# A change to a kernel

A Trainium2 kernel in Tile for eight cores. Each change is traced through the code before it is run; then its result is given, and at the end why.

## The inputs

From the reference program:

~~~python
D_MODEL = 1024
BATCH = 1
SEQ = 1024
DEPTH = 1
DEC_BATCH = 1
DEC_SEQ = 256
PAST_LEN = 128
DN_HEADS = 4
DN_DK = 128
DN_DV = 128
DN_QK = DN_HEADS * DN_DK
DN_V = DN_HEADS * DN_DV
DN_CHUNK = 64
CONV_K = 5
DN_CONV_CH = 2 * DN_QK + DN_V
SG_GROUPS = 4
SG_GROUP_DIM = 128
SG_WIDTH = SG_GROUPS * SG_GROUP_DIM
SG_CHUNK = 128
N_MEM = 256
XA_HEADS = 4
XA_HEAD_DIM = D_MODEL // XA_HEADS
D_FF = ((8 * D_MODEL + 3 * 256 - 1) // (3 * 256)) * 256
N_IN = DN_CONV_CH + 4 * DN_HEADS + DN_V + 2 * SG_WIDTH + 2 * D_MODEL
EPS = 1e-6
kernel_name = 'hybrid_deltanet_gmlp_memxattn_encoder'
_drawn_inputs = setup_float32
def setup_float32(seed: int = 0) -> dict:
    key = jax.random.key(0)
    ks = iter(jax.random.split(key, 48))
    f32 = jnp.float32
    nrm = lambda shape, fan: jax.random.normal(next(ks), shape, f32) * (fan ** -0.5)
    gain = lambda shape: 1.0 + 0.02 * jax.random.normal(next(ks), shape, f32)
    small = lambda shape: 0.02 * jax.random.normal(next(ks), shape, f32)
    nl = DEPTH
    a_log = jnp.log(jax.random.uniform(next(ks), (nl, 2, DN_HEADS), f32, 1.0, 16.0))
    dt = jnp.exp(jax.random.uniform(next(ks), (nl, 2, DN_HEADS), f32, np.log(1e-3), np.log(1e-1)))
    dt_bias = dt + jnp.log(-jnp.expm1(-dt))
    return {
        'x_prompt': jax.random.normal(next(ks), (BATCH, SEQ, D_MODEL), f32),
        'x_sample': jax.random.normal(next(ks), (DEC_BATCH, DEC_SEQ, D_MODEL), f32),
        'mem_prompt': jax.random.normal(next(ks), (BATCH, N_MEM, D_MODEL), f32),
        'mem_sample': jax.random.normal(next(ks), (DEC_BATCH, N_MEM, D_MODEL), f32),
        'norm_mix_w': gain((nl, D_MODEL)),
        'w_in': nrm((nl, D_MODEL, N_IN), D_MODEL),
        'conv_w': nrm((nl, CONV_K, DN_CONV_CH), CONV_K),
        'dn_a_log': a_log,
        'dn_dt_bias': dt_bias,
        'dn_norm_w': gain((nl, DN_DV)),
        'w_up_a': nrm((nl, DN_V, D_MODEL), DN_V),
        'sg_ln_w': gain((nl, SG_WIDTH)),
        'sg_ln_b': small((nl, SG_WIDTH)),
        'sg_w': nrm((nl, SG_GROUPS, SG_CHUNK, SG_CHUNK), SG_CHUNK),
        'sg_b': small((nl, SG_GROUPS, SG_CHUNK)),
        'w_up_b': nrm((nl, SG_WIDTH, D_MODEL), SG_WIDTH),
        'w_out': nrm((nl, D_MODEL, D_MODEL), D_MODEL),
        'norm_xa_w': gain((nl, D_MODEL)),
        'norm_mem_w': gain((nl, D_MODEL)),
        'xa_w_q': nrm((nl, D_MODEL, D_MODEL), D_MODEL),
        'xa_w_kv': nrm((nl, D_MODEL, 2 * D_MODEL), D_MODEL),
        'xa_w_o': nrm((nl, D_MODEL, D_MODEL), D_MODEL),
        'norm_ffn_w': gain((nl, D_MODEL)),
        'ffn_w_gate_up': nrm((nl, D_MODEL, 2 * D_FF), D_MODEL),
        'ffn_w_down': nrm((nl, D_FF, D_MODEL), D_FF),
        'final_norm_w': gain((D_MODEL,)),
    }
def setup_float32(seed=0):
    import zlib
    import numpy as np
    out = dict(_drawn_inputs(seed))
    spreads = {}
    factors = {'norm_mix_w': 3.59,
     'dn_norm_w': 7.843,
     'sg_ln_w': 7.599,
     'sg_ln_b': 8.0,
     'sg_b': 8.0,
     'norm_xa_w': 8.0,
     'norm_mem_w': 8.0,
     'norm_ffn_w': 15.284,
     'final_norm_w': 7.883}
    for name, (base, spread) in spreads.items():
        noise = np.random.default_rng([zlib.crc32(name.encode()), seed]).standard_normal(out[name].shape)
        drawn = base * np.exp(spread * noise) if base else spread * noise
        out[name] = __import__('jax').numpy.asarray(drawn.astype(out[name].dtype))
    for name, factor in factors.items():
        out[name] = (out[name] * factor).astype(out[name].dtype)
    return out
def setup_inputs():
    return {k: jnp.asarray(v).astype(jnp.bfloat16) for k, v in setup_float32(0).items()}
~~~

## The kernel

This version passes the check below. Parts that the changes do not touch are left out, as marked.

~~~python
import numpy as np
import ml_dtypes
import concourse.bass as bass
from concourse import mybir
from concourse.replica_groups import get_cc_xor_peer_info
BF = mybir.dt.bfloat16
F16 = mybir.dt.float16
F32 = mybir.dt.float32
AF = mybir.ActivationFunctionType
OP = mybir.AluOpType
AX = mybir.AxisListType
EPS = 1e-6
GROUP = [list(range(8))]
DBG = None
WB = 8
NP = 6
def input_shard_spec():
    return {}
def _tables():
    i = np.arange(128)
    p, t = i[:, None], i[None, :]
    blk = lambda s: (p // s) == (t // s)
# ... lines 23 to 48 left out
        m[36:38] = c > 0
        m[38:40] = c < 7
        cf[c, :, 4] = m
    return c16.astype(np.float16), cb.astype(ml_dtypes.bfloat16), cf
def kernel(tc, ins, outs):
    nc = tc.nc
    V, A, G, PE, SY = nc.vector, nc.scalar, nc.gpsimd, nc.tensor, nc.sync
    c16d, cbd, cfd = _tables()
    c16d = nc.inline_tensor(c16d, name="tab16")
    cbd = nc.inline_tensor(cbd, name="tabbf")
    cfd = nc.inline_tensor(cfd, name="tabf")
    pid = nc.partition_id()
    def dump(name, ap):
        if DBG is not None:
            d = nc.dram_tensor("dbg_" + name, list(ap.shape), ap.dtype)
            DBG[name] = "dbg_" + name
            SY.dma_start(out=d[tuple(slice(None) for _ in ap.shape)], in_=ap)
    with tc.sbuf_pool(name="per", bufs=1) as per, tc.sbuf_pool(name="wst", bufs=WB) as wst, tc.sbuf_pool(
        name="tmp", bufs=2
    ) as tmp, tc.tile_pool(name="ps", bufs=8, space=bass.MemoryType.PSUM) as pp:
        share = {}
        for grp in (
            ("diag", "kva", "ya"),
            ("PTX", "snd", "act"),
            ("hP", "knE", "h3"),
            ("hX", "DT", "prT"),
            ("hR", "kg", "h3r"),
            ("hc", "P1T", "qx"),
            ("xC", "pr"),
            ("cv", "QE", "mg"),
            ("PU", "xr"),
            ("ER", "xw"),
            ("X2", "ox"),
            ("QT", "sq"),
            ("rec", "ysa"),
            ("M0", "osq"),
            ("N0", "o16"),
            ("qsq", "og"),
            ("ktok", "yt0"),
            ("vn", "yt1"),
            ("ksq", "yt2"),
            ("hT", "h2"),
            ("dg", "st"),
        ):
            for n_ in grp:
                share[n_] = "s_" + grp[0]
        def ptile(shape, dt, name):
            return per.tile(shape, dt, name=name, tag=share.get(name, name))
        def ps(shape, dt=F32, name="ps"):
            return pp.tile(shape, dt, name=name, tag="ps", bufs=NP)
        def pf(shape, dt=F32, name="pf"):
            return pp.tile(shape, dt, name=name, tag="pf", bufs=8 - NP)
        win = ins["w_in"][0].rearrange("(k p) n -> p k n", p=128)
        eps = ptile([128, 1], F32, name="eps")
        V.memset(eps[:], EPS)
        warm = ptile([128, 1], F32, name="warm")
        A.activation(warm[:], eps[:], AF.Exp)
        xP = ptile([128, 1024], BF, name="xP")
        xX = ptile([40, 1024], BF, name="xX")
        xC = ptile([128, 1024], BF, name="xC")
        xp, xs = ins["x_prompt"], ins["x_sample"]
        zz = ptile([128, 128], BF, name="zz")
        V.memset(zz[:], 0.0)
        vA = ptile([128, 128], BF, name="vA")
        V.memset(vA[:], 0.0)
        vec = ptile([128, 128], BF, name="vec")
        V.memset(vec[:], 0.0)
        c16 = ptile([128, 12, 128], F16, name="c16")
        cb = ptile([128, 8, 128], BF, name="cb")
        cf = ptile([128, 6], F32, name="cf")
        SY.dma_start(out=xP[:], in_=xp[0, bass.ds(pid * 128, 128), :])
        A.dma_start(out=xX[32:34, :], in_=xp[0, bass.ds(((pid + 7) % 8) * 128 + 126, 2), :])
        SY.dma_start(out=xX[0:32, :], in_=xs[0, bass.ds(pid * 32, 32), :])
        A.dma_start(out=xX[34:36, :], in_=xp[0, bass.ds(((pid + 1) % 8) * 128, 2), :])
        SY.dma_start(out=xX[36:38, :], in_=xs[0, bass.ds(((pid + 7) % 8) * 32 + 30, 2), :])
        G.dma_start(out=cf[:], in_=cfd[bass.ds(pid, 1), :, :].rearrange("o p c -> (o p) c"))
        SY.dma_start(out=xX[38:40, :], in_=xs[0, bass.ds(((pid + 1) % 8) * 32, 2), :])
        G.dma_start(out=cb[:, 0, :], in_=cbd[:, 0, :])
        A.dma_start(out=vA[0:8, :], in_=ins["norm_mix_w"][0].rearrange("(k p) -> k p", p=128))
        SY.dma_start(out=c16[:, 0, :], in_=c16d[:, 0, :])
        A.dma_start(out=vA[40:100, :], in_=ins["conv_w"][0].rearrange("i (k p) -> (i k) p", p=128))
        wab = ptile([128, 8, 16], BF, name="wab")
        alt = ptile([128, 2, 8], BF, name="alt")
        A.dma_start(out=wab[:], in_=win[:, :, 1536:1552])
        G.dma_start(out=alt[:, 0, :], in_=ins["dn_a_log"][0].rearrange("a b -> (a b)").partition_broadcast(128))
        G.dma_start(out=alt[:, 1, :], in_=ins["dn_dt_bias"][0].rearrange("a b -> (a b)").partition_broadcast(128))
        def late_loads():
            SY.dma_start(out=c16[:, 1:12, :], in_=c16d[:, 1:12, :])
            SY.dma_start(out=cb[:, 1:8, :], in_=cbd[:, 1:8, :])
            for n, k in enumerate(("norm_xa_w", "norm_ffn_w", "norm_mem_w", "final_norm_w")):
                src = ins[k][:] if k == "final_norm_w" else ins[k][0]
                SY.dma_start(out=vec[n * 8 : n * 8 + 8, :], in_=src.rearrange("(k p) -> k p", p=128))
            SY.dma_start(out=vec[32:33, :], in_=ins["dn_norm_w"][:, :])
        prev = []
        hold = {}
        def after(d, name):
            tc.add_manual_dep(
                d.ins,
                hold[name].ins.name,
                mybir.DependencyInfo(mybir.DependencyClass.Sync, mybir.DependencyReason.DATA),
                reason="exchange",
            )
        def stream(t, parts, wait=None):
            for dst, src in parts:
                d = SY.dma_start(out=dst, in_=src)
                if wait:
                    after(d, wait)
                prev.append(d.ins)
                if len(prev) > 2:
                    tc.add_manual_dep(
# ... lines 159 to 164 left out
        def slot(name, shape):
            return wst.tile(shape, BF, name=name, tag="w")
        def chunk(name, shape, src, wait=None):
            t = slot(name, shape)
            return stream(t, [(t[:], src)], wait)
        w_qkv = [chunk("wqkv%d" % j, [128, 8, 512], win[:, :, 512 * j : 512 * j + 512]) for j in (1, 2, 0)]
        w_qkv = [w_qkv[2], w_qkv[0], w_qkv[1]]
# ... lines 172 to 174 left out
        w_ga = [chunk("w_ga%d" % j, [128, 8, 512], win[:, :, 3088 + 512 * j : 3600 + 512 * j]) for j in range(2)]
        w_gb = [chunk("w_gb%d" % j, [128, 8, 512], win[:, :, 4112 + 512 * j : 4624 + 512 * j]) for j in range(2)]
        memx = slot("memx", [128, 4, 1024])
        stream(
# ... lines 179 to 188 left out
        w_u = chunk("w_u", [128, 8, 512], win[:, :, 2064:2576])
        w_v = chunk("w_v", [128, 8, 512], win[:, :, 2576:3088])
        wsl = ptile([128, 4, 128], BF, name="wsl")
        SY.dma_start(out=wsl[:], in_=ins["sg_w"][0].rearrange("g t s -> t g s"))
        wslS = ptile([128, 128], BF, name="wslS")
        for g in range(4):
            SY.dma_start(out=wslS[32 * g : 32 * g + 32, :], in_=ins["sg_w"][0, g, bass.ds((pid % 4) * 32, 32), :])
        lnwb = ptile([128, 2, 512], BF, name="lnwb")
        SY.dma_start(out=lnwb[:, 0, :], in_=ins["sg_ln_w"][0].partition_broadcast(128))
        SY.dma_start(out=lnwb[:, 1, :], in_=ins["sg_ln_b"][0].partition_broadcast(128))
        sgb = ptile([1, 4, 128], BF, name="sgb")
        SY.dma_start(out=sgb[:], in_=ins["sg_b"][:, :, :])
# ... lines 201 to 210 left out
        V.memset(nhalf[:, 1:2], 0.5)
        def rsqrt(out, in_, scale):
            G.tensor_scalar(out=out, in0=in_, scalar1=scale, scalar2=EPS, op0=OP.mult, op1=OP.add)
            G.tensor_tensor(out=out, in0=out, in1=nhalf[: out.shape[0], 0:1].to_broadcast(list(out.shape)), op=OP.pow)
        ET = mybir.EngineType
        with tc.manual_schedule(engines={ET.PE, ET.DVE, ET.Activation, ET.Pool}):
# ... lines 217 to 220 left out
            scr = tmp.tile([128, 1024], BF, name="scr", bufs=1)
            A.activation(scr[:], xP[:], AF.Square, accum_out=ssx[:, 0:1])
            scr2 = tmp.tile([40, 1024], BF, name="scr2", tag="gv", bufs=1)
            V.scalar_tensor_tensor(
                out=scr2[:], in0=xX[:], scalar=1.0, in1=xX[:], op0=OP.mult, op1=OP.mult, accum_out=ssx[0:40, 1:2]
            )
            V.tensor_scalar(out=ssx[:, 0:2], in0=ssx[:, 0:2], scalar1=1.0 / 1024, scalar2=EPS, op0=OP.mult, op1=OP.add)
            G.tensor_tensor(out=ssx[:, 0:2], in0=ssx[:, 0:2], in1=nhalf[:, 0:1].to_broadcast([128, 2]), op=OP.pow)
            pz = ps([128, 128])
            def busy(n):
                for _ in range(n):
                    PE.matmul(pz[:], lhsT=zz[:], rhs=zz[:], start=True, stop=True)
# ... lines 233 to 241 left out
            hc = ptile([128, 8, 168], F16, name="hc")
            hT = ptile([128, 8, 160], F16, name="hT")
            hCT = ptile([128, 8, 128], F16, name="hCT")
            def wb(w, n):
                return w.unsqueeze(2).to_broadcast([128, 8, n])
# ... lines 247 to 264 left out
            busy(14)
            V.tensor_copy(out=hT[:, :, 0:128], in_=hc[:, :, 2:130])
            V.tensor_copy(out=hT[:, :, 128:160], in_=hc[:, :, 134:166])
            dump("hT", hT[:])
            diag = ptile([128, 60, 128], F16, name="diag")
            vTh = ptile([128, 60], F32, name="vTh")
# ... lines 271 to 274 left out
            def diagonals(ti):
                for n, (i, j) in enumerate((i, j) for j in range(2) for i in range(5)):
                    m = i * 12 + ti + j
                    if ti < 4 and n % 3 == 1:
                        A.activation(diag[:, m, :], I16, AF.Copy, scale=vTh[:, m : m + 1])
                        continue
                    eng = G if n % 3 == 2 else V
                    eng.tensor_scalar(out=diag[:, m, :], in0=I16, scalar1=vTh[:, m : m + 1], scalar2=None, op0=OP.mult)
            def project(b, half, eng):
                pq = ps([128, 2, 168])
                for j in range(2):
                    c0 = (half * 2 + j) * 128
                    for k in range(8):
                        PE.matmul(
                            pq[:, j, :], lhsT=w_qkv[b][:, k, c0 : c0 + 128], rhs=hc[:, k, :], start=k == 0, stop=k == 7
                        )
                ti = b * 4 + half * 2
                (A.copy if eng is A else V.tensor_copy)(out=cv[:, ti : ti + 2, :], in_=pq[:])
            def conv(b, half, mk=ps):
                ti = b * 4 + half * 2
                pc = mk([128, 2, 164])
                for j in range(2):
                    for i in range(5):
# ... lines 298 to 304 left out
                th = tmp.tile([128, 2, 164], F16, name="th")
                last = A.activation(th[:], pc[:], AF.Tanh)
                for dst_, c in ((cq, slice(0, 128)), (cqS, slice(132, 164))):
                    V.scalar_tensor_tensor(
                        out=dst_[:, ti : ti + 2, :], in0=th[:, :, c], scalar=1.0, in1=pc[:, :, c], op0=OP.add, op1=OP.mult
                    )
                return last
            hR = ptile([128, 8, 128], F16, name="hR")
            for a in range(4):
                G.tensor_copy(out=hR[:, :, 32 * a : 32 * a + 32], in_=hT[:, :, 128:160])
            diagonals(4)
            project(1, 0, V)
            alf = ptile([128, 2, 10], F32, name="alf")
            V.tensor_copy(out=alf[:, :, 0:8], in_=alt[:])
            def pick(dst, src):
                t4 = tmp.tile([128, 4, 4], F32, name="t4")
                for a in range(2):
                    V.tensor_tensor(
                        out=t4[:, 2 * a : 2 * a + 2, :],
                        in0=src[:, a, :].rearrange("p (b h) -> p b h", h=4),
                        in1=maskh.unsqueeze(1).to_broadcast([128, 2, 4]),
                        op=OP.mult,
                    )
                t5 = tmp.tile([128, 4], F32, name="t5")
                V.tensor_reduce(out=t5[:], in_=t4[:], axis=AX.X, op=OP.add)
                V.tensor_copy(out=dst, in_=t5[:].rearrange("p (a b) -> p a b", a=2))
            pick(alf[:, :, 8:10], alf[:, :, 0:8])
# ... lines 332 to 395 left out
            def kT(h):
                return cq[:, 4 + h, :] if h < 4 else cqS[:, 4:8, :].rearrange("p h t -> p (h t)")
            def qT(h):
                return cq[:, h, :] if h < 4 else cqS[:, 0:4, :].rearrange("p h t -> p (h t)")
# ... lines 400 to 402 left out
            DT = ptile([128, 10, 128], F16, name="DT")
# ... lines 404 to 435 left out
            PU = ptile([128, 10, 2, 128], F16, name="PU")
            PTX = ptile([128, 3, 10, 128], F16, name="PTX")
            P, T, X = (PTX[:, j] for j in range(3))
            bc = lambda m, n: m.unsqueeze(1).to_broadcast([128, n, 128])
            def gram(src, lo, n):
                return src[:, 0:4, :] if n == 4 else bc(src[:, 4, :], 2)
            for lo, n in groups:
# ... lines 443 to 453 left out
        for lev in range(4):
            for lo, n in groups:
                sl = slice(lo, lo + n)
                for hf in range(0, n, 2):
                    i0 = lo + hf
                    hs = slice(i0, i0 + 2)
                    lo_c, hi_c = (0, 1) if lev == 0 else (0, 2) if lev < 3 else (1, 2)
                    if lev == 2:
                        lo_c, hi_c = 0, 2
# ... lines 463 to 465 left out
                    if lev < 3:
# ... lines 467 to 470 left out
                        if lev < 2:
                            (A.copy if lev else V.tensor_copy)(out=PU[:, hs, 0, :], in_=p2[:, :, 0, :])
                    if lev > 0:
                        V.tensor_tensor(out=PU[:, hs, 1, :], in0=PU[:, hs, 1, :], in1=p2[:, :, hi_c - lo_c - 1, :], op=OP.add)
        def head(i):
            return i % 4 if i < 8 else 4
        nrm = ptile([128, 5], F32, name="nrm")
        G.tensor_tensor(out=nrm[:], in0=ssk[:], in1=nhalf[:, 1:2].to_broadcast([128, 5]), op=OP.pow)
# ... lines 479 to 485 left out
        V.tensor_tensor(out=kgs[:, 8:10], in0=gdif[:, 8:10], in1=rss[:, 4:5].to_broadcast([128, 2]), op=OP.mult)
        for ti in (8, 10, 0, 2):
            if ti < 8:
                with tc.issue_after(pu_done.ins):
                    diagonals(ti)
            with tc.issue_after(pg_done.ins):
                conv_done = conv(ti // 4, (ti % 4) // 2, pf)
            if ti == 10:
                ktok = ptile([128, 5, 128], F16, name="ktok")
                vn = ptile([128, 5, 128], F16, name="vn")
                ptk = pf([128, 5, 128], F16)
                ptv = pf([128, 5, 128], F16)
                for h in range(5):
                    PE.transpose(ptk[:, h, :], kT(h), I16)
                    PE.transpose(ptv[:, h, :], cq[:, 8 + h, :] if h < 4 else cqS[:, 8:12, :].rearrange("p h t -> p (h t)"), I16)
                A.copy(out=ktok[:], in_=ptk[:])
                for h in range(5):
# ... lines 503 to 509 left out
        vT2 = ptile([128, 128], F32, name="vT2")
        pv = pf([128, 128], BF)
        PE.transpose(pv[:], vec[:], Ib)
        with tc.issue_after(lev_done.ins):
            A.copy(out=vT2[:], in_=pv[:])
        w_xa, w_ffn, w_mem, w_fin = (vT2[:, 8 * n : 8 * n + 8] for n in range(4))
        w_dn = vT2[:, 32:33]
        qsq = ptile([128, 5, 128], BF, name="qsq")
        V.tensor_tensor(out=qsq[:, 0:4, :], in0=cq[:, 0:4, :], in1=cq[:, 0:4, :], op=OP.mult)
        V.tensor_tensor(out=qsq[:, 4, :], in0=qT(4), in1=qT(4), op=OP.mult)
        pq5 = pf([128, 5])
        for h in range(5):
            PE.matmul(pq5[:, h : h + 1], lhsT=qsq[:, h, :], rhs=c16[:, 5, 0:1], start=True, stop=True)
        qe5 = ptile([128, 5], F32, name="qe5")
        V.tensor_scalar(out=qe5[:], in0=pq5[:], scalar1=EPS * 128, scalar2=EPS * EPS * 128, op0=OP.mult, op1=OP.add)
        for lo, n in ((0, 4), (4, 1)):
            pn = pf([128, n, 128])
            for h in range(lo, lo + n):
                PE.matmul(pn[:, h - lo, :], lhsT=kT(h), rhs=qT(h), start=True, stop=True)
            for h in range(lo, lo + n):
                V.tensor_scalar(out=N0[:, h, :], in0=pn[:, h - lo, :], scalar1=rss[:, h : h + 1], scalar2=None, op0=OP.mult)
        ER = ptile([128, 10, 128], F16, name="ER")
        for lo, n, tid in ((0, 4, (1,) * 4), (4, 4, (2,) * 4), (8, 2, (3, 4))):
            pe_ = pf([128, n, 128])
            for j in range(n):
                gb = g16[:, lo + j : lo + j + 1].to_broadcast([128, 128])
                PE.matmul(pe_[:, j, :], lhsT=gb, rhs=c16[:, tid[j], :], start=True, stop=True)
            A.activation(ER[:, lo : lo + n, :], pe_[:], AF.Exp)
        for lo, n in groups:
# ... lines 539 to 542 left out
        for j in range(3):
            for lo, n in groups:
# ... lines 545 to 559 left out
                if j < 2 and n == 4:
                    t_done = A.copy(out=T[:, sl, :], in_=ptn[:])
                V.tensor_tensor(out=PU[:, sl, 1, :], in0=PU[:, sl, 1, :], in1=pun[:], op=OP.add)
        dg = ptile([128, 8, 2, 128], F16, name="dg")
        with tc.issue_after(kg_done.ins):
            for q in range(2):
                for j in range(8):
# ... lines 567 to 572 left out
        for c in range(5):
            pu = ps([128, 2, 256])
            for i in range(2):
                n_ = 2 * c + i
                PE.matmul(pu[:, i, 0:128], lhsT=PU[:, n_, 1, :], rhs=vn[:, head(n_), :], start=True, stop=True)
                PE.matmul(pu[:, i, 128:256], lhsT=PU[:, n_, 1, :], rhs=knE[:, n_, :], start=True, stop=True)
            if c == 4:
                uw_done = V.tensor_copy(out=uw[:, 8:10, :], in_=pu[:])
                continue
            (A.copy if c % 2 else V.tensor_copy)(out=uw[:, 2 * c : 2 * c + 2, :], in_=pu[:])
        snd = ptile([128, 8, 2, 256], F16, name="snd")
        for h in range(4):
            for q in range(2):
                pa = ps([128, 2, 256])
                r = slice(0, 128) if q == 0 else slice(32 * h, 32 * h + 32)
                tp = {} if q == 0 else dict(tile_position=(32 * h, 0))
                for d in range(2):
                    i = d * 4 + h if q == 0 else 8 + d
                    PE.matmul(pa[:, d, 0:128], lhsT=uw[r, i, 128:256], rhs=kg[r, i, :], start=True, stop=True, **tp)
                    PE.matmul(pa[:, d, 128:256], lhsT=kg[r, i, :], rhs=uw[r, i, 0:128], start=True, stop=True, **tp)
                V.tensor_tensor(
                    out=snd[:, 2 * h : 2 * h + 2, q, 0:128],
                    in0=dg[:].rearrange("p (d h) q c -> p h q d c", d=2)[:, h, q],
                    in1=pa[:, :, 0:128],
                    op=OP.add,
                )
                A.copy(out=snd[:, 2 * h : 2 * h + 2, q, 128:256], in_=pa[:, :, 128:256])
        dump("snd", snd[:])
        rec = ptile([128, 8, 2, 256], F16, name="rec")
        with tc.collective(replica_groups=GROUP, shared_outs=[rec[:]], sems=1) as cc:
            (rs,) = cc.sems
            cc.remote_dma_broadcast_einops(
# ... lines 605 to 610 left out
        QE = ptile([128, 10, 128], F16, name="QE")
        for lo, n in groups:
            if n == 4:
                V.tensor_tensor(out=QE[:, lo : lo + 4, :], in0=ER[:, lo : lo + 4, :], in1=cq[:, 0:4, :], op=OP.mult)
            else:
                for d in range(2):
                    V.tensor_tensor(
# ... lines 618 to 622 left out
        for lo, n in groups:
# ... lines 624 to 627 left out
        QT = ptile([128, 10, 128], F16, name="QT")
        for lo, n in groups:
# ... lines 630 to 635 left out
        V.memset(st[:], 0.0)
        flat = lambda ap: ap.rearrange("p o q c -> p (o q) c")
        for stp in range(7):
            c, nx = ((pid % 2) * (7 - 2 * s_) + s_ for s_ in (stp, stp + 1))
# ... lines 640 to 643 left out
            p1 = ps([128, 2, 128])
            for q in range(2):
                mm = PE.matmul(
                    p1[:, q, :],
                    lhsT=rec[:, bass.ds(c, 1), q, 0:128].rearrange("p o c -> p (o c)"),
                    rhs=st[:, bass.ds(c, 1), q, :].rearrange("p o c -> p (o c)"),
                    start=True,
                    stop=True,
                )
            if stp == 1:
                scan_mm = mm
            scan_done = V.tensor_tensor(out=flat(st[:, bass.ds(nx, 1), :, :]), in0=p1[:], in1=flat(Bc), op=OP.add)
        rst = ptile([128, 8, 256], F16, name="rst")
        with tc.collective(replica_groups=GROUP, shared_outs=[rst[:]], sems=1) as cc:
            (rs,) = cc.sems
            cc.remote_dma_broadcast_einops(rst[:], st[:].rearrange("p r q c -> p r (q c)"), remote_sem=rs, rearrange="R p S f -> S p R f")
            cc.wait_inc(rs, 16, acquire=[rst[:]])
        dump("rst", rst[:])
        last_mm = [None]
        def proj(wt, w0, ntile, rhs_, nk, width=160, mk=ps):
            j = 0
            while j < ntile:
                n = min(3, ntile - j)
                p_ = mk([128, n, width])
                for a in range(n):
                    for k in range(nk):
                        last_mm[0] = PE.matmul(
                            p_[:, a, :], lhsT=wt(j + a, k), rhs=rhs_[:, k, :], start=k == 0, stop=k == nk - 1
                        )
                yield j, n, p_
                j += n
        gg = ptile([128, 4, 160], F16, name="gg")
        for j, n, p_ in proj(lambda t, k: w_dg[:, k, t * 128 : t * 128 + 128], 0, 4, hT, 8, mk=pf):
            tg = tmp.tile([128, 3, 160], F16, name="tg")
            A.activation(tg[:, 0:n, :], p_[:], AF.Tanh, scale=0.5)
            V.scalar_tensor_tensor(out=gg[:, j : j + n, :], in0=tg[:, 0:n, :], scalar=1.0, in1=p_[:], op0=OP.add, op1=OP.mult)
        V.tensor_scalar(out=gg[:], in0=gg[:], scalar1=w_dn, scalar2=0.25, op0=OP.mult, op1=OP.mult)
        sg = ptile([128, 2, 8, 160], F16, name="sg")
        for n_, w_ in enumerate(w_ga):
            lo = 4 * n_
            for j, n, p_ in proj(lambda t, k: w_[:, k, t * 128 : t * 128 + 128], 0, 4, hT, 8, mk=pf):
                A.activation(sg[:, 0, lo + j : lo + j + n, :], p_[:], AF.Tanh, scale=0.5)
        wsT = ptile([128, 5, 128], BF, name="wsT")
        pt = pf([128, 5, 128], BF)
        for g in range(4):
            PE.transpose(pt[:, g, :], wsl[:, g, :], Ib)
        PE.transpose(pt[:, 4, :], wslS[:], Ib)
        V.tensor_copy(out=wsT[:], in_=pt[:])
        sv_ = []
        ug = ptile([128, 4, 160], F16, name="ug")
        for j, n, p_ in proj(lambda t, k: w_u[:, k, t * 128 : t * 128 + 128], 0, 4, hT, 8, mk=pf):
            A.activation(ug[:, j : j + n, :], p_[:], AF.Gelu_apprx_tanh)
        rm = ptile([128, 4], F32, name="rm")
        for j in range(4):
            scr = tmp.tile([128, 1024], BF, name="scr", bufs=1)
            with tc.issue_after(t_done.ins):
                A.activation(scr[:], memx[:, j, :], AF.Square, accum_out=rm[:, j : j + 1])
        rsqrt(rm[:], rm[:], 1.0 / 1024)
        memT = ptile([128, 8, 512], F16, name="memT")
        with tc.issue_after(scan_mm.ins):
            for j in range(4):
                pt = pf([128, 8, 128], BF)
                for k in range(8):
                    PE.transpose(pt[:, k, :], memx[:, j, 128 * k : 128 * k + 128], Ib)
                A.copy(out=memT[:, :, 128 * j : 128 * j + 128], in_=pt[:])
            kvs = ptile([128, 1024], F16, name="kvs")
            kvk = ptile([128, 4, 128], F16, name="kvk")
            for j in range(4):
                p_ = pf([128, 256])
                for k in range(8):
                    PE.matmul(
                        p_[:], lhsT=memT[:, k, 128 * j : 128 * j + 128], rhs=wkvw[:, k, :], start=k == 0, stop=k == 7
                    )
                A.activation(kvk[:, j, :], p_[:, 0:128], AF.Copy, scale=rm[:, j : j + 1])
                A.activation(kvs[:, 512 + 128 * j : 640 + 128 * j], p_[:, 128:256], AF.Copy, scale=rm[:, j : j + 1])
            pt = pf([128, 4, 128], F16)
            for j in range(4):
                PE.transpose(pt[:, j, :], kvk[:, j, :], I16)
            A.copy(out=kvs[:, 0:512], in_=pt[:].rearrange("p a b -> p (a b)"))
        scr = tmp.tile([128, 1024], BF, name="scr", bufs=1)
        with tc.issue_after(t_done.ins):
            A.activation(scr[:], xC[:], AF.Square, accum_out=ssx[:, 2:3])
        rsqrt(ssx[:, 2:3], ssx[:, 2:3], 1.0 / 1024)
        hC = tmp.tile([128, 1024], F16, name="hC", tag="gv", bufs=1)
        with tc.issue_after(uw_done.ins):
            V.tensor_scalar(out=hC[:], in0=xC[:], scalar1=ssx[:, 2:3], scalar2=None, op0=OP.mult)
        with tc.issue_after(scan_mm.ins):
            pt = pf([128, 8, 128], F16)
            for k in range(8):
                PE.transpose(pt[:, k, :], hC[:, 128 * k : 128 * k + 128], I16)
        with tc.issue_after(scan_done.ins):
            V.tensor_tensor(out=hCT[:], in0=pt[:], in1=wb(w_mix, 128), op=OP.mult)
        for src, nm in ((hT[:, :, 0:128], "P"), (hCT[:], "C")):
            with tc.issue_after(scan_mm.ins):
                p_ = pf([128, 512])
                for k in range(8):
                    PE.matmul(p_[:], lhsT=src[:, k, :], rhs=w_v[:, k, :], start=k == 0, stop=k == 7)
            gv = tmp.tile([128, 512], F32, name="gv", tag="gv", bufs=1)
            A.activation(gv[:], p_[:], AF.Gelu_apprx_tanh)
            with tc.issue_after(scan_done.ins):
                bs = tmp.tile([128, 6], F32, name="bs")
                V.bn_stats(out=bs[:], in_=gv[:])
                mv = tmp.tile([128, 2], F32, name="mv")
                V.bn_aggr(out=mv[:], in_=bs[:])
                rv_ = tmp.tile([128, 1], F32, name="rv_")
                rsqrt(rv_[:], mv[:, 1:2], 1.0)
                vv = ptile([128, 512], F16, name="vv" + nm)
                V.tensor_scalar(out=vv[:], in0=gv[:], scalar1=mv[:, 0:1], scalar2=rv_[:], op0=OP.subtract, op1=OP.mult)
                V.tensor_tensor(out=vv[:], in0=vv[:], in1=lnwb[:, 0, :], op=OP.mult)
                V.tensor_tensor(out=vv[:], in0=vv[:], in1=lnwb[:, 1, :], op=OP.add)
            sv_.append(vv)
        kva = ptile([128, 8, 1024], F16, name="kva")
        with tc.collective(replica_groups=GROUP, shared_outs=[kva[:]], sems=1) as cc:
            (rs,) = cc.sems
            cc.remote_dma_broadcast_einops(kva[:], kvs[:], remote_sem=rs, repeat="R p f -> S p R f")
            cc.wait_inc(rs, 16, acquire=[kva[:]])
        poP, poS = ps([128, 4, 128]), ps([128, 128])
        for d in range(2):
            PE.matmul(
                poS[:], lhsT=X2[:, 8 + d, :], rhs=uw[:, 8 + d, 0:128], start=d == 0, stop=False, skip_group_check=True
            )
        for d in range(2):
            for h in range(4):
                PE.matmul(
                    poS[32 * h : 32 * h + 32, :],
                    lhsT=QT[:, 8 + d, 32 * h : 32 * h + 32],
                    rhs=rst[:, 2 * h + d, 128:256],
                    start=False,
                    stop=d == 1,
                    skip_group_check=True,
                    tile_position=(0, 32 * h),
                )
        for h in range(4):
            for d in range(2):
                i = d * 4 + h
                PE.matmul(poP[:, h, :], lhsT=X2[:, i, :], rhs=uw[:, i, 0:128], start=d == 0, stop=False)
                po_done = PE.matmul(poP[:, h, :], lhsT=QT[:, i, :], rhs=rst[:, 2 * h + d, 0:128], start=False, stop=d == 1)
        po = [poP[:, h, :] for h in range(4)] + [poS[:]]
        r5 = ptile([128, 5], F32, name="r5")
        osq = ptile([128, 5, 128], BF, name="osq")
        for h in (4, 0, 1, 2, 3):
            A.activation(osq[:, h, :], po[h], AF.Square, accum_out=r5[:, h : h + 1])
        V.scalar_tensor_tensor(out=r5[:], in0=r5[:], scalar=1.0 / 128, in1=qe5[:], op0=OP.mult, op1=OP.add)
        hold["rst"] = G.tensor_tensor(out=r5[:], in0=r5[:], in1=nhalf[:, 0:1].to_broadcast([128, 5]), op=OP.pow)
        with tc.issue_after(po_done.ins):
            for n_, w_ in enumerate(w_gb):
                lo = 4 * n_
                for j, n, p_ in proj(lambda t, k: w_[:, k, t * 128 : t * 128 + 128], 0, 4, hT, 8, mk=pf):
                    A.activation(sg[:, 1, lo + j : lo + j + n, :], p_[:], AF.Tanh, scale=0.5)
        gb_done = last_mm[0]
        o16 = ptile([128, 5, 128], F16, name="o16")
        pt = ps([128, 5, 128], F16)
        for h in (4, 0, 1, 2, 3):
            if h in (0, 2):
                V.tensor_scalar(out=o16[:, h, :], in0=po[h], scalar1=r5[:, h : h + 1], scalar2=None, op0=OP.mult)
            else:
                A.activation(o16[:, h, :], po[h], AF.Copy, scale=r5[:, h : h + 1])
            with tc.issue_after(gb_done.ins):
                PE.transpose(pt[:, h, :], o16[:, h, :], I16)
        og = ptile([128, 4, 160], F16, name="og")
        V.tensor_tensor(
            out=og[:, :, 128:160], in0=pt[:, 4, :].rearrange("p (h t) -> p h t", h=4), in1=gg[:, :, 128:160], op=OP.mult
        )
        for hf in range(2):
            hs = slice(2 * hf, 2 * hf + 2)
            V.tensor_tensor(out=og[:, hs, 0:128], in0=pt[:, hs, :], in1=gg[:, hs, 0:128], op=OP.mult)
        dump("og", og[:])
        with tc.issue_after(po_done.ins):
            pmP = pf([128, 4, 128])
            pmS = pf([128, 4, 32])
            for g in range(4):
                PE.matmul(pmP[:, g, :], lhsT=sv_[0][:, 128 * g : 128 * g + 128], rhs=wsT[:, g, :], start=True, stop=False)
                PE.matmul(pmP[:, g, :], lhsT=ones_row, rhs=sgb[:, g, :], start=False, stop=True)
            for g in range(4):
                PE.matmul(
                    pmS[:, g, :],
                    lhsT=sv_[1][:, 128 * g : 128 * g + 128],
                    rhs=wsT[:, 4, 32 * g : 32 * g + 32],
                    start=True,
                    stop=False,
                )
                PE.matmul(pmS[:, g, :], lhsT=ones_row, rhs=sgbS[:, g, :], start=False, stop=True)
        yb = ptile([128, 4, 160], F16, name="yb")
        for pm_, c in ((pmP, slice(0, 128)), (pmS, slice(128, 160))):
            V.scalar_tensor_tensor(out=yb[:, :, c], in0=pm_[:], scalar=0.5, in1=ug[:, :, c], op0=OP.mult, op1=OP.mult)
        dump("yb", yb[:])
        mg2 = ptile([128, 8, 160], F16, name="mg2")
        for j, n, p_ in proj(lambda t, k: w_upb[:, k, t * 128 : t * 128 + 128], 0, 8, yb, 4, mk=pf):
            V.scalar_tensor_tensor(
                out=mg2[:, j : j + n, :], in0=sg[:, 1, j : j + n, :], scalar=1.0, in1=p_[:], op0=OP.add, op1=OP.mult
            )
        w_upa = chunk("w_upa", [128, 4, 1024], ins["w_up_a"][0].rearrange("(k p) n -> p k n", p=128), "rec")
        def wcols(name, key, waits):
            s = ins[key][0].rearrange("(k p) n -> p k n", p=128)
            return [
                chunk("%s%d" % (name, j), [128, 8, 512], s[:, :, 512 * j : 512 * j + 512], w) for j, w in enumerate(waits)
            ]
        w_o = wcols("w_out", "w_out", ("rec", "rst"))
        w_q = wcols("w_q", "xa_w_q", ("rst", "rst"))
        w_xo = wcols("w_xo", "xa_w_o", (None, None))
        gus = ins["ffn_w_gate_up"][0].rearrange("(k p) n -> p k n", p=128)
        dns = ins["ffn_w_down"][0].rearrange("(k p) n -> p k n", p=128)
        mg = ptile([128, 8, 160], F16, name="mg")
        for j, n, p_ in proj(lambda t, k: w_upa[:, k, t * 128 : t * 128 + 128], 0, 8, og, 4):
            V.scalar_tensor_tensor(
                out=mg[:, j : j + n, :], in0=sg[:, 0, j : j + n, :], scalar=1.0, in1=p_[:], op0=OP.add, op1=OP.mult
            )
            V.tensor_tensor(out=mg[:, j : j + n, :], in0=mg[:, j : j + n, :], in1=mg2[:, j : j + n, :], op=OP.add)
        def wc(wl):
            return lambda t, k: wl[t // 4][:, k, (t % 4) * 128 : (t % 4) * 128 + 128]
        xr = ptile([128, 8, 160], F32, name="xr")
        sq = ptile([128, 8, 160], BF, name="sq")
        h2 = ptile([128, 8, 160], F16, name="h2")
        for lo, n in ((0, 3), (3, 3), (6, 2)):
# ... lines 858 to 886 left out
            for a in range(n):
                t = lo + a
                if a == 1:
                    V.tensor_scalar(out=h2[:, t, :], in0=p_[:, a, :], scalar1=w_xa[:, t : t + 1], scalar2=None, op0=OP.mult)
                else:
                    A.activation(h2[:, t, :], p_[:, a, :], AF.Copy, scale=w_xa[:, t : t + 1])
            A.activation(sq[:, lo : lo + n, :], p_[:], AF.Square)
            V.tensor_copy(out=xr[:, lo : lo + n, :], in_=p_[:])
        dump("x1", xr[:])
        def rms():
            pd = ps([128, 160])
            for k in range(8):
                PE.matmul(pd[:], lhsT=cb[:, 6, :], rhs=sq[:, k, :], start=k == 0, stop=k == 7)
            r_ = tmp.tile([128, 160], F32, name="r_", bufs=1)
            A.activation(r_[:], pd[:], AF.Sqrt, bias=eps[:])
            V.reciprocal(out=r_[:], in_=r_[:])
            return r_
        def rows(r_, n):
            return r_[:].unsqueeze(1).to_broadcast([128, n, 160])
        r2 = rms()
        qx = ptile([128, 8, 160], F16, name="qx")
        def query(lo, n):
            p_ = ps([128, n, 160])
            for a in range(n):
                for k in range(8):
                    PE.matmul(p_[:, a, :], lhsT=wc(w_q)(lo + a, k), rhs=h2[:, k, :], start=k == 0, stop=k == 7)
            V.tensor_tensor(out=qx[:, lo : lo + n, :], in0=p_[:], in1=rows(r2, n), op=OP.mult)
# ... lines 914 to 916 left out
        def softmax(p_, s0, ns):
# ... lines 918 to 920 left out
            for a in range(s0, s0 + ns):
                A.activation(
                    pr[:, a, :],
                    p_[:, a - s0, :],
                    AF.Exp,
                    scale=1.0 / 16,
                    bias=mx[:, a : a + 1],
                    accum_out=sm[:, a : a + 1],
# ... lines 929 to 965 left out
        def transposed(s):
            pt = ps([128, 2, 128], F16)
            for mt in range(2):
                PE.transpose(pt[:, mt, :], pr[:, s, 128 * mt : 128 * mt + 128], I16)
            (A.copy if s % 2 else V.tensor_copy)(out=prT[:, s], in_=pt[:])
        ox = ptile([128, 8, 160], F16, name="ox")
        pox = [ps([128, 2, 160]) for _ in range(4)]
        def values(h, sample):
            for a in range(2):
                t = 2 * h + a
                v0 = 768 if sample else 512
                for mt in range(2):
                    PE.matmul(
                        pox[h][:, a, 128:160] if sample else pox[h][:, a, 0:128],
                        lhsT=kva[:, t, v0 + 128 * mt : v0 + 128 * mt + 128],
                        rhs=prT[:, 4, mt, 32 * h : 32 * h + 32] if sample else prT[:, h, mt, :],
                        start=mt == 0,
                        stop=mt == 1,
                    )
# ... lines 985 to 988 left out
        for h in range(3):
            values(h, True)
            (V.tensor_copy if h % 2 else A.copy)(out=ox[:, 2 * h : 2 * h + 2, :], in_=pox[h][:])
        transposed(3)
        values(3, False)
        values(3, True)
        V.tensor_copy(out=ox[:, 6:8, :], in_=pox[3][:])
        h3r = ptile([128, 8, 160], F16, name="h3r")
        for j, n, p_ in proj(wc(w_xo), 0, 8, ox, 8):
            V.tensor_tensor(out=xr[:, j : j + n, :], in0=xr[:, j : j + n, :], in1=p_[:], op=OP.add)
            for a in range(n):
                t = j + a
                if a == 1:
                    V.tensor_scalar(out=h3r[:, t, :], in0=xr[:, t, :], scalar1=w_ffn[:, t : t + 1], scalar2=None, op0=OP.mult)
                else:
                    A.activation(h3r[:, t, :], xr[:, t, :], AF.Copy, scale=w_ffn[:, t : t + 1])
            A.activation(sq[:, j : j + n, :], xr[:, j : j + n, :], AF.Square)
        dump("x2", xr[:])
        r3 = rms()
        h3 = ptile([128, 8, 160], F16, name="h3")
        V.tensor_tensor(out=h3[:], in0=h3r[:], in1=rows(r3, 8), op=OP.mult)
        act = ptile([128, 22, 160], BF, name="act")
        w_gu = [None] * 11
        for c in range(11):
# ... lines 1013 to 1022 left out
            for z, p_ in ((0, pg_), (1, pu_)):
                for a in range(2):
                    for k in range(8):
                        PE.matmul(
                            p_[:, a, :],
                            lhsT=w_gu[c][:, k, z, a * 128 : a * 128 + 128],
                            rhs=(h3r if c < 2 else h3)[:, k, :],
                            start=k == 0,
                            stop=k == 7,
                        )
            sa = tmp.tile([128, 2, 160], F32, name="sa")
            if c < 2:
                V.tensor_tensor(out=sa[:], in0=pg_[:], in1=rows(r3, 2), op=OP.mult)
                su = tmp.tile([128, 2, 160], F32, name="su", tag="gv", bufs=1)
                V.tensor_tensor(out=su[:], in0=pu_[:], in1=rows(r3, 2), op=OP.mult)
                A.activation(sa[:], sa[:], AF.Silu)
                V.tensor_tensor(out=act[:, 2 * c : 2 * c + 2, :], in0=sa[:], in1=su[:], op=OP.mult)
            else:
                A.activation(sa[:], pg_[:], AF.Silu)
                V.tensor_tensor(out=act[:, 2 * c : 2 * c + 2, :], in0=sa[:], in1=pu_[:], op=OP.mult)
# ... lines 1043 to 1061 left out
        for lo, n in ((0, 3), (3, 3), (6, 2)):
# ... lines 1063 to 1084 left out
        V.reciprocal(out=rf[:], in_=rf[:])
        yt = [ptile([128, 512], BF, name="yt0"), ptile([128, 512], BF, name="yt1"), ptile([128, 256], BF, name="yt2")]
        flat3 = lambda ap: ap.rearrange("p a b -> p (a b)")
        V.tensor_scalar(out=yt[0][:], in0=flat3(xtP[0][:]), scalar1=rf[:, 0:1], scalar2=None, op0=OP.mult)
        A.activation(yt[1][:], flat3(xtP[1][:]), AF.Copy, scale=rf[:, 0:1])
        V.tensor_scalar(out=yt[2][:], in0=flat3(xtS[:]), scalar1=rf[:, 1:2], scalar2=None, op0=OP.mult)
# ... lines 1091 to 1124 left out
~~~

## The check

Each version is built for the chip and then run in the instruction-level simulator with its race detector on. The run must end, and the outputs must be finite and agree with the reference within bounds. A version can fail by a data race, a semaphore race, a deadlock, NaN or inf, wrong values, a read of memory that it has not written, or a refusal by the build. The simulator fills memory that was never written with NaN and refuses most reads of bytes that still belong to an earlier tile. Tile gives a tile its slot at its first write; tiles of one tag take their slots in the order in which the code first writes them, while other ready work may be reordered; a deadlock over slots is found when the kernel is built. The race detector takes semaphore waits and drains, with what follows from them, as order. Queue order serves between TensorE's matmuls and transposes, except in the row-tile case below; on another engine it does not order a compute instruction's write after an earlier compute instruction's read, whatever the distance. It also counts as data races, when nothing orders them, two engines on one PSUM bank and 32-partition quadrant, reads included; two matmuls from different row tiles of one tiling mode into one bank and quadrant; and two Pool instructions in which different Q7 cores both read or both write the same 16 partitions, the cores being counted from each operand's start partition. A wait on an engine's compute instruction covers its earlier compute instructions. Most reads of SBUF or PSUM bytes last written under another tensor's name are refused, padding included.

## Change 1, to the kernel above

~~~diff
--- before.py
+++ after.py
@@ -88,6 +88,7 @@
             ("vn", "yt1"),
             ("ksq", "yt2"),
             ("hT", "h2"),
+            ("memT", "gvC"),
             ("dg", "st"),
         ):
             for n_ in grp:
@@ -683,6 +684,10 @@
             lo = 4 * n_
             for j, n, p_ in proj(lambda t, k: w_[:, k, t * 128 : t * 128 + 128], 0, 4, hT, 8, mk=pf):
                 A.activation(sg[:, 0, lo + j : lo + j + n, :], p_[:], AF.Tanh, scale=0.5)
+        for n_, w_ in enumerate(w_gb):
+            lo = 4 * n_
+            for j, n, p_ in proj(lambda t, k: w_[:, k, t * 128 : t * 128 + 128], 0, 4, hT, 8, mk=pf):
+                A.activation(sg[:, 1, lo + j : lo + j + n, :], p_[:], AF.Tanh, scale=0.5)
         wsT = ptile([128, 5, 128], BF, name="wsT")
         pt = pf([128, 5, 128], BF)
         for g in range(4):
@@ -733,25 +738,6 @@
                 PE.transpose(pt[:, k, :], hC[:, 128 * k : 128 * k + 128], I16)
         with tc.issue_after(scan_done.ins):
             V.tensor_tensor(out=hCT[:], in0=pt[:], in1=wb(w_mix, 128), op=OP.mult)
-        for src, nm in ((hT[:, :, 0:128], "P"), (hCT[:], "C")):
-            with tc.issue_after(scan_mm.ins):
-                p_ = pf([128, 512])
-                for k in range(8):
-                    PE.matmul(p_[:], lhsT=src[:, k, :], rhs=w_v[:, k, :], start=k == 0, stop=k == 7)
-            gv = tmp.tile([128, 512], F32, name="gv", tag="gv", bufs=1)
-            A.activation(gv[:], p_[:], AF.Gelu_apprx_tanh)
-            with tc.issue_after(scan_done.ins):
-                bs = tmp.tile([128, 6], F32, name="bs")
-                V.bn_stats(out=bs[:], in_=gv[:])
-                mv = tmp.tile([128, 2], F32, name="mv")
-                V.bn_aggr(out=mv[:], in_=bs[:])
-                rv_ = tmp.tile([128, 1], F32, name="rv_")
-                rsqrt(rv_[:], mv[:, 1:2], 1.0)
-                vv = ptile([128, 512], F16, name="vv" + nm)
-                V.tensor_scalar(out=vv[:], in0=gv[:], scalar1=mv[:, 0:1], scalar2=rv_[:], op0=OP.subtract, op1=OP.mult)
-                V.tensor_tensor(out=vv[:], in0=vv[:], in1=lnwb[:, 0, :], op=OP.mult)
-                V.tensor_tensor(out=vv[:], in0=vv[:], in1=lnwb[:, 1, :], op=OP.add)
-            sv_.append(vv)
         kva = ptile([128, 8, 1024], F16, name="kva")
         with tc.collective(replica_groups=GROUP, shared_outs=[kva[:]], sems=1) as cc:
             (rs,) = cc.sems
@@ -783,22 +769,32 @@
         osq = ptile([128, 5, 128], BF, name="osq")
         for h in (4, 0, 1, 2, 3):
             A.activation(osq[:, h, :], po[h], AF.Square, accum_out=r5[:, h : h + 1])
-        V.scalar_tensor_tensor(out=r5[:], in0=r5[:], scalar=1.0 / 128, in1=qe5[:], op0=OP.mult, op1=OP.add)
+        r5_done = V.scalar_tensor_tensor(out=r5[:], in0=r5[:], scalar=1.0 / 128, in1=qe5[:], op0=OP.mult, op1=OP.add)
         hold["rst"] = G.tensor_tensor(out=r5[:], in0=r5[:], in1=nhalf[:, 0:1].to_broadcast([128, 5]), op=OP.pow)
-        with tc.issue_after(po_done.ins):
-            for n_, w_ in enumerate(w_gb):
-                lo = 4 * n_
-                for j, n, p_ in proj(lambda t, k: w_[:, k, t * 128 : t * 128 + 128], 0, 4, hT, 8, mk=pf):
-                    A.activation(sg[:, 1, lo + j : lo + j + n, :], p_[:], AF.Tanh, scale=0.5)
-        gb_done = last_mm[0]
+        for src, nm in ((hT[:, :, 0:128], "P"), (hCT[:], "C")):
+            with tc.issue_after(po_done.ins):
+                p_ = pf([128, 512])
+                for k in range(8):
+                    v_done = PE.matmul(p_[:], lhsT=src[:, k, :], rhs=w_v[:, k, :], start=k == 0, stop=k == 7)
+            gv = tmp.tile([128, 512], F32, name="gv", tag="gv", bufs=1) if nm == "P" else ptile([128, 512], F32, name="gvC")
+            A.activation(gv[:], p_[:], AF.Gelu_apprx_tanh)
+            with tc.issue_after(r5_done.ins):
+                bs = tmp.tile([128, 6], F32, name="bs")
+                V.bn_stats(out=bs[:], in_=gv[:])
+                mv = tmp.tile([128, 2], F32, name="mv")
+                V.bn_aggr(out=mv[:], in_=bs[:])
+                rv_ = tmp.tile([128, 1], F32, name="rv_")
+                rsqrt(rv_[:], mv[:, 1:2], 1.0)
+                vv = ptile([128, 512], F16, name="vv" + nm)
+                V.tensor_scalar(out=vv[:], in0=gv[:], scalar1=mv[:, 0:1], scalar2=rv_[:], op0=OP.subtract, op1=OP.mult)
+                V.tensor_tensor(out=vv[:], in0=vv[:], in1=lnwb[:, 0, :], op=OP.mult)
+                V.tensor_tensor(out=vv[:], in0=vv[:], in1=lnwb[:, 1, :], op=OP.add)
+            sv_.append(vv)
         o16 = ptile([128, 5, 128], F16, name="o16")
         pt = ps([128, 5, 128], F16)
         for h in (4, 0, 1, 2, 3):
-            if h in (0, 2):
-                V.tensor_scalar(out=o16[:, h, :], in0=po[h], scalar1=r5[:, h : h + 1], scalar2=None, op0=OP.mult)
-            else:
-                A.activation(o16[:, h, :], po[h], AF.Copy, scale=r5[:, h : h + 1])
-            with tc.issue_after(gb_done.ins):
+            V.tensor_scalar(out=o16[:, h, :], in0=po[h], scalar1=r5[:, h : h + 1], scalar2=None, op0=OP.mult)
+            with tc.issue_after(v_done.ins):
                 PE.transpose(pt[:, h, :], o16[:, h, :], I16)
         og = ptile([128, 4, 160], F16, name="og")
         V.tensor_tensor(
~~~

### Trace

1. Hunks in order.
(a) `share` gains `("memT", "gvC")`: both names map to tag `s_memT` in `per`, `bufs=1`.
(b) The `w_gb` projection moves up behind `w_ga`, without `issue_after(po_done.ins)`: `pf` banks, `sg[:, 1]`, weight tag `w`.
(c) The `w_v`/layer-norm block leaves its place before the `kva` exchange.
(d) `r5_done` names an existing DVE instruction. The `w_v` block returns after the `pow` on `r5`, its matmuls after `po_done`, its DVE work after `r5_done`. The second `gv` becomes `gvC`. `gb_done` goes and `v_done` comes.
(e) All five `o16` scalings run on VectorE; the transposes follow `v_done`.

2. Space for (a). `memT` is [128, 8, 512] F16, 8 × 512 × 2 = 8192 bytes per partition. `gvC` is [128, 512] F32, 2048 bytes. The tag takes the larger, so `s_memT` stays at 8192. In `tmp`, tag `gv` keeps its 2048-byte members. Nothing grows.

3. Does `gvC` overwrite a live `memT`? The printed readers of `memT` are the 32 matmuls with `lhsT=memT[:, k, 128 * j : 128 * j + 128]`, all written before `kva`. `gvC` gets its slot at its first write, `A.activation(gv[:], p_[:], AF.Gelu_apprx_tanh)` in the trip "C". The slot release depends on every `memT` accessor, so ScalarE gets a wait on the PE readers. No reader of `memT` is printed later. The Gelu writes all 512 elements and `V.bn_stats(out=bs[:], in_=gv[:])` reads those same 512 under the name `gvC`, so no stale `memT` bytes are read.

4. Tag `gv`, `bufs=1`. First writes in code order: `scr2`, `hC`, `gv` (trip "P"), `su`. Trip "P" waits for the eight transposes of `hC`; `su` waits for the last read of `gv`, the subtract into `vvP`. Each predecessor finishes without needing its successor. Removing the second `gv` from the tag only removes a wait.

5. Moved `w_gb` projection. `w_gb` chunks are streamed straight after `w_ga`, with no `wait` argument, and `hT` is complete before `diag`. Each chunk gives trips (j=0, n=3) and (j=3, n=1): `pf` tiles of 3 × 160 × 4 = 1920 and 640 bytes, each within a 2048-byte bank. For n_=0 the columns are `sg[:, 1, 0:3]` and `3:4`; for n_=1 `4:7` and `7:8`. All eight are written, before `mg2` reads them. The lambda over `w_` is consumed inside its own loop trip, so late binding picks the right chunk.

6. Could the order of `pf` slots deadlock? The tag has 8 − 6 = 2 slots. The new order is: `gg`, `w_ga`, `w_gb`, `wsT`, `w_u`, four `memx` transposes, four `kv` tiles, `kvk` transpose, `hC` transpose, v "P", v "C", `pmP`, `pmS`, then `w_upb`. The `memx` ones wait for `scan_mm`; the scan uses `ps`, not `pf`. The `hC` tile is freed by `hCT`, after `scan_done`. Trip "P" waits for `po_done`, whose accumulation group has the operands `X2`, `uw`, `QT` and `rst`, and whose output is in `ps`. None of them needs a `pf` tile from trip "P" onward.

7. Continuing that order: v "C" needs `hCT` and a slot; Gelu "P" frees the slot for `pmP`, Gelu "C" that for `pmS`. Neither Gelu needs `r5_done`: the wrapper around `rsqrt` and DVE work starts after it. `issue_after` makes edges only on DVE there, so the two Pool instructions rest on the data edge from `mv`. That edge is sufficient because `V.bn_aggr` writes `mv` before `rsqrt` reads it.

8. Is there a cycle through `v_done`? After the loop it names the k=7 matmul of trip "C". It depends on `hCT`, `w_v`, its slot and `po_done`. The transposes wait for it and for `o16`, which depends on `r5`, `osq` and `po`. No line of the v block reads `o16`, `pt` or `og`, so the edges run one way. `pmP` needs `vvP`, `pmS` needs `vvC`; `og` needs the transposes; `yb` and `og` meet only at `mg`.

9. Weight slots, tag `w`, 8 buffers. The order of chunk first writes is unchanged. `w_gb` is released earlier, `w_v` later, after `po_done`. Does `po_done` need a weight loaded behind `w_v`? Its printed ancestors use `w_qkv`, `wab` and, through `kva` only for later queries, `wkvw`; no `w_upa` or `w_out`. `hold["rst"]` is still the `pow`, which does not need the v block. Some allocations are in omitted lines and no full count is formed; the dependence direction suffices for what is printed.

10. `o16` on VectorE. One tensor input from PSUM, a [128, 1] SBUF `r5` scalar, output SBUF F16: legal by the Trainium skill's PSUM page, which lets VectorE read PSUM at any element-aligned dtype. Does it collide with ScalarE's squares on the `poP` bank? All five squares write `r5` columns, read by `r5_done`, then by the `pow`, and `o16` reads its result. ScalarE has therefore finished with both banks; the old ScalarE/VectorE mix is gone.

11. `pt` in `ps` is 5 × 128 × 2 = 1280 bytes, one bank. Transposes write it, and the `og` products on DVE wait on those through the RAW edge. The v matmuls use separate `pf` banks. The two tiles live together never share a bank.

12. Does moved work lose an input? `hT` shares a tag with `h2`; the v "P" matmul is now among its last readers, but `h2` is first written in the later `xr` loop, after release. `hCT` has no partner listed, and `lnwb` is loaded once. `sv_` is appended "P" then "C" before `sv_[0]` and `sv_[1]` are read, so indices hold.

13. Values: the layer-norm arithmetic and Gelu are identical, `bn_stats` covers the same 512 elements, and `o16` keeps the same product on another engine. `gb_done` has no remaining printed use. `vvP` and `vvC` keep separate `ptile` names, so trip "C" does not displace the data for `pmP`.

14. Weighing up: no printed access loses its ordering, and slot edges remain acyclic. The riskiest new access is ScalarE's write of `gvC` over `memT`, closed by the release of `memT` after the 32 `lhsT=memT[...]` matmuls that precede it in the code. Residual risk lies in omitted weight-slot lines. The forecast is a pass.

Verdict before the run: it passes the check (chance of passing: 87 in 100).

### Result

The version passed the check.

## Why change 1 passed

A near version was refused by the build:

~~~text
ValueError: Not enough space for pool "tmp" with 12.6875 kb per partition, max_allocated=0 in MemoryType.SB. There was 11.25 kb per partition left
Pool allocated at kernel.py:75
~~~

From that version to this one:

~~~diff
--- before.py
+++ after.py
@@ -89,4 +89,5 @@
             ("ksq", "yt2"),
             ("hT", "h2"),
+            ("memT", "gvC"),
             ("dg", "st"),
         ):
@@ -776,5 +777,5 @@
                 for k in range(8):
                     v_done = PE.matmul(p_[:], lhsT=src[:, k, :], rhs=w_v[:, k, :], start=k == 0, stop=k == 7)
-            gv = tmp.tile([128, 512], F32, name="gv" + nm, tag="gv" if nm == "P" else "gv2", bufs=1)
+            gv = tmp.tile([128, 512], F32, name="gv", tag="gv", bufs=1) if nm == "P" else ptile([128, 512], F32, name="gvC")
             A.activation(gv[:], p_[:], AF.Gelu_apprx_tanh)
             with tc.issue_after(r5_done.ins):
~~~

The tightest place is SBUF space. The near version gave the second Gelu output a tag of its own in `tmp`, through `tag="gv" if nm == "P" else "gv2"`. That [128, 512] F32 tile costs 2048 bytes (2 kb) per partition with `bufs=1`. The message asks 12.6875 kb for `tmp` with 11.25 kb left, an excess of 1.4375 kb. Without `gv2` the sum is 10.6875 kb, which leaves 0.5625 kb.

The passing version puts `gvC` in `per` under `("memT", "gvC")`. `memT` takes 8192 bytes, so the shared slot does not grow. The rule, from the tile language and the message, is that with `bufs=1` tiles of one tag share a slot of the largest size and that the pools must fit.

The reuse is safe. `gvC` gets its slot at its first write, the Gelu of trip "C". That slot waits for the readers of `memT`, the 32 matmuls with `lhsT=memT[:, k, 128 * j : 128 * j + 128]`. They precede it in the code and do not depend on it. The Gelu writes all 512 elements before `bn_stats` reads them.

On a chip. No chip run of this version is shown, and a pass in the simulator leaves that open.

The trace in hindsight. Steps 2 and 3 decided it: no growth, and the `memT` slot reused after its readers. One slip: step 9 lists among the ancestors of `po_done` "through `kva` only for later queries, `wkvw`". The accumulation group of `po_done` reads `X2`, `uw`, `QT` and `rst`, not `kva`, and the printed reader of `kva` is `values`. The argument there survives without it. Step 9 is right that the chunk order of tag `w` is unchanged, since the diff moves no chunk call, but it left the slot count open because some allocations are in left-out lines. Naming `wab` as a printed ancestor is a guess, since its reader is not printed. The pass settles the doubt about weight and `pf` slots for this build.

To carry over. When a change gives a tile its own tag to break a reuse chain, add its bytes to the pool; when it shares a dead tile's tag instead, check the size and that the old tile's readers precede the new tile's first write without depending on it.
